# A change to a kernel

A Trainium2 kernel in raw Bass. Each change is traced through the code before it is run; then its result is given, and at the end why.

## The inputs

From the reference program:

~~~python
D_MODEL = 1024
BATCH = 1
SEQ = 512
DEPTH = 2
N_A = DEPTH // 2
N_B = DEPTH - N_A
N_VRES = max(N_A - 1, 0)
HEAD_DIM = 64
N_HEADS = D_MODEL // HEAD_DIM
D_FF = 4 * D_MODEL
DECAY_LORA = 64
AAA_LORA = 64
MV_LORA = 32
GATE_LORA = 160
Q_BLOCK = 128
N_MOD = 6
NORM_EPS = 1e-6
GN_EPS = 64e-5
L2_EPS = 1e-12
CTX_LEN = 256
GRID_W = 64
N_MIXERS = 2
EXPAND = 2
D_INNER = EXPAND * D_MODEL
MLSTM_HEADS = 4
MLSTM_HEAD_DIM = D_INNER // MLSTM_HEADS
CHUNK = 64
CONV_K = 3
FOURIER_GROUPS = 8
FOURIER_GROUP_DIM = D_INNER // FOURIER_GROUPS
N_MLSTM_LAYERS = (DEPTH + 1) // 2
N_FOURIER_LAYERS = DEPTH // 2
LAST_MLSTM = ((DEPTH - 1) // N_MIXERS) * N_MIXERS
EPS = 1e-6
H = MLSTM_HEADS
DH = MLSTM_HEAD_DIM
_drawn_inputs = setup_inputs
def setup_inputs(seed=0):
    out = dict(first_inputs(seed))
    for name, value in second_inputs(seed + 1).items():
        if name != "x":
            out[name + "_2"] = value
    return out
def setup_inputs(seed=0):
    import zlib
    import numpy as np
    out = dict(_drawn_inputs(seed))
    spreads = {}
    factors = {'rw_w1': 8.0,
     'rw_w2': 8.0,
     'rw_kk': 3.925,
     'rw_ka': 3.745,
     'rw_lnw': 4.175,
     'rw_lnb': 6.234,
     'kv_norm_g': 8.0,
     'kv_mod_b': 8.0,
     'kv_kg': 8.0,
     'fx_qg': 8.0,
     'm_conv_b_2': 2.97,
     'm_b_i_2': 8.0}
    for name, (base, spread) in spreads.items():
        noise = np.random.default_rng([zlib.crc32(name.encode()), seed]).standard_normal(out[name].shape)
        drawn = base * np.exp(spread * noise) if base else spread * noise
        out[name] = __import__('jax').numpy.asarray(drawn.astype(out[name].dtype))
    for name, factor in factors.items():
        out[name] = (out[name] * factor).astype(out[name].dtype)
    return out
~~~

## The kernel

This version passes the check below. Parts that the changes do not touch are left out, as marked.

~~~python
from contextlib import ExitStack
import numpy as np
import concourse.bass as bass
from concourse import mybir
F32 = mybir.dt.float32
F32R = mybir.dt.float32r
ACT = mybir.ActivationFunctionType
ALU = mybir.AluOpType
AX = mybir.AxisListType
ds = bass.ds
P = 128
T = 512
D = 1024
KT = D // P
# ... lines 15 to 17 left out
E2 = 2048
ET = E2 // P
CH = 64
NC = T // CH
BLK = 2048
RAW, SPL = 2, 2
COND_TURN = 12
# ... lines 25 to 31 stand in the diff
    return np.ascontiguousarray(np.asarray(v).reshape(-1, P).T)
def blocks(w, width=256, kt=8):
    w = np.asarray(w)
    rows, n = w.shape
    b = w.reshape(rows // (P * kt), kt, P, n // width, width).transpose(3, 0, 2, 1, 4)
    b = b.reshape(-1, P, kt * width)
    out = np.zeros((b.shape[0], P, BLK), w.dtype)
# ... lines 39 to 44 left out
def stream(x):
    def mlp(i):
        up, down = x["mlp_up"][i], x["mlp_down"][i]
# ... lines 48 to 71 left out
    seq += [("split", f"mlp0_{j}", b) for j, b in enumerate(mlp(0))]
# ... lines 73 to 79 left out
    seq += [("split", f"mlp1_{j}", b) for j, b in enumerate(mlp(1))]
    w_in = x["m_w_in_2"][0]
    wif = np.asarray(x["m_w_if_2"][0])
    for h in range(4):
        c = slice(512 * h, 512 * (h + 1))
# ... lines 85 to 104 left out
def vectors(x):
# ... lines 106 to 125 left out
    bias = np.zeros((P, 1), np.float32)
# ... lines 127 to 140 left out
    up, upi = same * (i[:, None] < i[None]), same * (i[:, None] <= i[None])
# ... lines 142 to 159 left out
def layout(x):
    seq = stream(x)
    vec, con = vectors(x), constants()
# ... lines 163 to 172 left out
    vat, cat = {}, {}
    for table, parts in ((vat, vec), (cat, con)):
# ... lines 175 to 185 left out
class Engine:
    def __init__(self, book, name):
        self.book, self.name, self.latest = book, name, None
        self.made, self.took = {}, {}
    def up(self, sem):
        self.made[sem] = self.made.get(sem, 0) + 1
        self.latest = sem
        return sem, 1
    def up16(self, sem):
        self.made[sem] = self.made.get(sem, 0) + 16
        self.latest = sem
        return sem, 16
# ... lines 198 to 201 left out
    def last(self):
        return self.latest, self.book.base.get(self.latest, 0) + self.made[self.latest]
    def need(self, sem, k=1):
        self.took[sem] = self.took.get(sem, 0) + k
        return sem, self.book.base.get(sem, 0) + self.took[sem]
# ... lines 207 to 212 left out
    def loop(self, e, n, body):
# ... lines 214 to 226 left out
        self.nc, self.ctx, self.base, self.sems = nc, ctx, {}, {}
        self.engines = [Engine(self, n) for n in ("pe", "act", "dve", "pool", "sp")]
    def sem(self, name):
        if name not in self.sems:
            self.sems[name] = self.ctx.enter_context(self.nc.semaphore(name))
        return self.sems[name]
# ... lines 233 to 237 left out
def program(nc, A, out, plan, vat, cat, stop=None):
    ctx = ExitStack()
    with ctx:
        book = Book(nc, ctx)
        PE, AC, VE, GP, SP = book.engines
        sem = book.sem
        def fixed(name, shape, dt=F32):
            return ctx.enter_context(nc.sbuf_tensor(name, shape, dt))
# ... lines 246 to 252 left out
        vec = fixed("vec_sb", [P, A["vec"].shape[1]])
# ... lines 254 to 267 left out
        def tiles(name, at, n=None, dt=F32, shape=None):
            shape = shape or [P, n, T]
            words = int(np.prod(shape[1:]))
            assert at * T + words <= NT * T, (name, at, words, NT)
            if name not in named:
                named[name] = nc.alloc_sbuf_tensor_at(name, shape, dt, offset=off0 + at * 2048)
            return named[name]
        ps = ctx.enter_context(nc.psum_tensor("ps", [P, 8, 512], F32))
        def V(name, i=None, n=1):
            at, width = vat[name]
            return vec[:, at:at + width] if i is None else vec[:, at + i:at + i + n]
        def C(name):
            at, width = cat[name]
            return con[:, at:at + width]
        ident, ones, head = C("ident"), C("ones"), C("head")
        raws = [kind for kind, _, n in plan for _ in range(n)]
        seqno, firsts, n_split, n_raw = [], {}, 0, 0
        for kind, name, n in plan:
# ... lines 286 to 300 left out
        def load_weights(sp, upto):
            upto = min(upto, len(raws))
            while sent["dma"] < upto:
# ... lines 304 to 313 left out
                def one(k, i):
# ... lines 315 to 327 left out
        def split_weights(pool, upto):
            upto = min(upto, n_split)
            while sent["pool"] < upto:
# ... lines 331 to 337 left out
                def one(k, i):
# ... lines 339 to 427 left out
        def norm_act(e, src, bank_no, shift=None, n=T, hi=None):
# ... lines 429 to 433 left out
            e.activation(rms[:, 0, :n], ps[:, bank_no, :n], ACT.Sqrt, bias=C("epsn"),
                         scale=1.0 / D).then_inc(*AC.up(sem("rms")))
            if hi is not None:
                for k in range(KT):
                    e.wait_ge(*AC.need(sem("scaled")))
                    e.activation(hi(k), nt[:, k % 2, :n], ACT.Identity,
                                 bias=shift(k)).then_inc(*AC.up(sem("rounded")))
        def norm_dve(e, src, gain, shift=None, n=T, hi=None, lo=None, plain=None):
# ... lines 442 to 496 left out
                def _(sp):
                    for j, b in enumerate(bufs):
                        n = int(np.prod(b.shape[1:]))
                        sp.dma_start(out[:, j * 4096:j * 4096 + n], b[:].rearrange("p k c -> p (k c)")).then_inc(*SP.up16(sem("dbg")))
                        sp.wait_ge(*SP.need(sem("dbg"), 16))
        x_sb = tiles("x", 0, KT)
# ... lines 503 to 506 left out
                sp.dma_start(vec[:], A["vec"]).then_inc(*SP.up16(sem("vec_loaded")))
# ... lines 508 to 514 left out
            def _(pool):
                for k, name in enumerate(LAGGED):
                    pool.memset(started[:, k:k + 1], 0.0).then_inc(*GP.up(sem(name)))
                split_weights(pool, ahead("mod0")[1])
            @block.scalar
            def _(act):
                act.wait_ge(*AC.need(sem("vec_loaded"), 16))
                act.activation(cact[:], V("c"), ACT.Silu).then_inc(*AC.up(sem("cond")))
                act.activation(cact3[:].rearrange("p c k -> p (c k)"), V("c3"),
                               ACT.Silu).then_inc(*AC.up(sem("cond")))
            @block.tensor
            def _(pe):
                pe.wait_ge(*PE.need(sem("cond"), 2))
                cond_blocks(pe, "mod0", cact[:].rearrange("p (k c) -> p k c", c=1), 1, ps[:, 7, :])
            @block.vector
            def _(dve):
                dve.wait_ge(w_cond, firsts["mod0"][1] + 8)
                dve.wait_ge(*VE.need(sem("vec_loaded"), 16))
                dve.tensor_tensor(mod[0][:, :16], ps[:, 7, :16], V("modb0", 0, 16), ALU.add).then_inc(*VE.up(sem("dve")))
# ... lines 534 to 537 left out
            def _(dve):
                dve.memset(hpad[:, :, 0:1], 0.0).then_inc(*VE.up(sem("dve")))
                gains(dve, 0, V("nmix0"), mod[0][:, 8:16])
                norm_dve(dve, lambda k: x_sb[:, k], lambda k: coef[:, 0, k:k + 1], lambda k: mod[0][:, k:k + 1],
                         plain=lambda k: hpad[:, k, 1:])
            @block.scalar
            def _(act):
                norm_act(act, lambda k: x_sb[:, k], 7)
            @block.tensor
            def _(pe):
                norm_pe(pe, 7)
# ... lines 549 to 557 left out
        with nc.Block() as block:
            names = ("wr", "w1", "a1", "wk", "wv", "w2a2", "g1")
            @block.sync
            def _(sp):
                load_weights(sp, ahead(*names)[0])
            @block.gpsimd
            def _(pool):
                split_weights(pool, ahead(*names)[1])
# ... lines 566 to 582 left out
            def _(dve):
# ... lines 584 to 604 left out
                for n in range(2):
                    rr = slice(64 * n, 64 * n + 64)
# ... lines 607 to 612 left out
            def _(act):
# ... lines 614 to 629 left out
                for n, func in enumerate((ACT.Tanh, ACT.Copy)):
                    rr = slice(64 * n, 64 * n + 64)
# ... lines 632 to 654 left out
        t1, t2, t3, t4 = (work(f"t{j}", shape=[P, T]) for j in range(1, 5))
# ... lines 656 to 683 left out
        with nc.Block() as block:
            @block.sync
            def _(sp):
                load_weights(sp, ahead("ada0c")[0])
# ... lines 688 to 716 left out
            def _(pe):
                n_act, n_dve = WKV_ACT, WKV_DVE
                def turn_of(e, i, conditions=COND_TURN):
# ... lines 720 to 874 left out
            def _(act):
# ... lines 876 to 878 left out
                def turn_of(e, i):
# ... lines 880 to 887 left out
                    for half in range(2):
# ... lines 889 to 892 left out
                        for name, to in (("BT", bt), ("AT", xav), ("KT", kt), ("A2", a2), ("A2T", a2t), ("AV", xav),
                                         ("A4", ad), ("A4T", adt), ("A8", a2), ("TD", a2t), ("M", ad), ("MT", adt),
                                         ("M2", a2), ("FG", fg)):
                            for g in range(2):
# ... lines 897 to 907 left out
                                if name in ("AT", "AV"):
                                    src = src.rearrange("p (c t) -> p c t", c=2)
# ... lines 910 to 922 left out
            def _(dve):
# ... lines 924 to 926 left out
                def turn_of(e, i):
                    b = wkv_bank
                    kx, rx, vx, wx, ax = (tile_of(z, i) for z in (k_sb, r_sb, v_sb, w_sb, a_sb))
                    def step(o, s=chain):
                        o.then_inc(*VE.up(s))
                        e.wait_ge(*VE.last())
# ... lines 933 to 953 left out
                    for half in range(2):
                        for h in range(2):
                            rr, tc = slice(64 * h, 64 * h + 64), slice(256 * half, 256 * half + 256)
# ... lines 957 to 966 left out
                        def src(name, g, n=256):
# ... lines 968 to 970 left out
                        def add(name, g, to, other):
# ... lines 972 to 1004 left out
                            taken(e.tensor_scalar(st[:, (c + 1) % 2], ps[:, b["S", half, c], :P], wc[:, tl:tl + 1],
                                                  None, ALU.mult))
# ... lines 1007 to 1046 left out
            def _(sp):
                load_weights(sp, ahead(*names)[0])
            @block.gpsimd
            def _(pool):
                split_weights(pool, ahead(*names)[1])
            @block.tensor
            def _(pe):
                block_of(pe, firsts["g2"][1], 0, sgh, sgl, 2, D)
                pe.wait_ge(*PE.need(sem("x_ready"), KT))
                linear(pe, "wo", hh, hl)
            @block.scalar
            def _(act):
                for k in range(KT):
                    act.wait_ge(*AC.need(acc_free[k % NACC]))
                    act.activation(hh[:, k], yg[:, k % 2], ACT.Copy).then_inc(*AC.up(sem("rounded")))
                act.dma_start(x_sb[:], A["xT"]).then_inc(*AC.up16(sem("x_again")))
# ... lines 1063 to 1100 left out
                def _(dve):
                    norm_dve(dve, lambda k: x_sb[:, k], lambda k: coef[:, gain_no, k:k + 1],
                             lambda k: shift[:, k:k + 1], hi=lambda k: hh[:, k], lo=lambda k: hl[:, k])
                @block.scalar
                def _(act):
                    norm_act(act, lambda k: x_sb[:, k], 7, lambda k: shift[:, k:k + 1], hi=lambda k: hh[:, k])
                @block.tensor
                def _(pe):
                    norm_pe(pe, 7)
# ... lines 1110 to 1118 left out
                def _(sp):
                    load_weights(sp, ahead(*names)[0])
                @block.gpsimd
                def _(pool):
                    split_weights(pool, ahead(*names)[1])
# ... lines 1124 to 1183 left out
            def _(sp):
                load_weights(sp, ahead(*names)[0])
            @block.gpsimd
            def _(pool):
                split_weights(pool, ahead(*names)[1])
            @block.tensor
            def _(pe):
                linear(pe, "kvk", hh, hl)
                block_of(pe, firsts["kvf"][1], 0, hh, hl, KT, P)
                for j in range(4):
                    tokens_of(pe, firsts["kvv"][1] + j, 0, hh, hl)
# ... lines 1195 to 1233 left out
            def _(sp):
                load_weights(sp, ahead("fq")[0])
            @block.gpsimd
            def _(pool):
                split_weights(pool, ahead("fq")[1])
            @block.tensor
            def _(pe):
                linear(pe, "fq", hh, hl)
# ... lines 1242 to 1256 left out
        with nc.Block() as block:
# ... lines 1258 to 1281 left out
            def _(act):
# ... lines 1283 to 1289 left out
                act.activation(qk_rms[:], ps[:, 5:7, :64], ACT.Sqrt, bias=C("epsn"),
                               scale=1.0 / 64).then_inc(*AC.up(sem("qk_rms")))
# ... lines 1292 to 1297 left out
            def _(dve):
                dve.wait_ge(*VE.need(sem("f_turned")))
                dve.tensor_copy(ftok[:], ps[:, 7, :64].rearrange("p (t h) -> p t h", h=16)).then_inc(*VE.up(sem("dve")))
                dve.wait_ge(*VE.need(sem("qk_rms")))
                dve.reciprocal(qk_rms[:], qk_rms[:]).then_inc(*VE.up(sem("qk_inverse")))
# ... lines 1303 to 1317 left out
        with nc.Block() as block:
            @block.tensor
            def _(pe):
# ... lines 1321 to 1326 left out
                def scores(e, i, n, free=None):
                    h, t = items[n]
                    rr = slice(64 * h, 64 * h + 64)
# ... lines 1330 to 1341 left out
                def values(e, i, h):
                    rr = slice(64 * h, 64 * h + 64)
# ... lines 1344 to 1350 left out
                def turn_of(e, i, more=True):
# ... lines 1352 to 1369 left out
            def _(act):
                def select(e, i):
                    for h in range(2):
                        src = ident[:16, ds(2 * i + h, 1)] if not isinstance(i, int) else ident[:16, 2 * i + h:2 * i + h + 1]
# ... lines 1374 to 1381 left out
                def turn_of(e, i, more=True):
# ... lines 1383 to 1399 left out
            def _(dve):
# ... lines 1401 to 1403 left out
                def step(e, o, s=chain):
                    o.then_inc(*VE.up(s))
                    e.wait_ge(*VE.last())
# ... lines 1407 to 1429 left out
                def gate(e, i, h):
                    rr = slice(64 * h, 64 * h + 64)
                    e.wait_ge(*VE.need(sem("o_done")))
                    step(e, e.tensor_tensor(otile[rr], ps[rr, 6], one_of(g_sb, i)[rr], ALU.mult), sem("o_gated"))
                def turn_of(e, i, more=True):
# ... lines 1435 to 1455 left out
            def _(sp):
                load_weights(sp, ahead("fo")[0])
            @block.gpsimd
            def _(pool):
                split_weights(pool, ahead("fo")[1])
            @block.tensor
            def _(pe):
                linear(pe, "fo", oh, ol)
            @block.vector
            def _(dve):
                add_to_x(dve, lambda m: mod[1][:, ds(16 + m, 1)])
# ... lines 1467 to 1474 left out
                def _(dve):
                    norm_dve(dve, lambda k: x[:, k], lambda k: g[:, k:k + 1],
                             plain=lambda k: out_tiles[:, k])
                @block.scalar
                def _(act):
                    norm_act(act, lambda k: x[:, k], 7)
                @block.tensor
                def _(pe):
                    norm_pe(pe, 7)
# ... lines 1484 to 1490 left out
        for src, gain_no, shift, part, n in ((x_sb, 5, ada0[:, 0, 0:8], LAT, T), (ctx_sb, 6, ada0[:, 1, 0:8],
                                                                                   slice(0, TX), TX)):
# ... lines 1493 to 1495 left out
                def _(dve):
                    norm_dve(dve, lambda k: src[:, k], lambda k: coef[:, gain_no, k:k + 1],
                             lambda k: shift[:, k:k + 1], n=n, hi=lambda k: h2h[:, k, part],
                             lo=lambda k: h2l[:, k, part])
                @block.scalar
                def _(act):
                    norm_act(act, lambda k: src[:, k], 7, lambda k: shift[:, k:k + 1], n=n, hi=lambda k: h2h[:, k, part])
                    if n == T:
                        act.dma_start(ctx_sb[:], A["cT"]).then_inc(*AC.up16(sem("ctx_loaded")))
                        act.wait_ge(*AC.last())
                @block.tensor
                def _(pe):
                    norm_pe(pe, 7, n=n)
# ... lines 1509 to 1515 left out
        d_s = nc.dram_tensor("d_s", (4, P, 6, T), F32, kind="Internal").ap()
        d_v = nc.dram_tensor("d_v", (4, P, 6, T), F32, kind="Internal").ap()
        d_x = nc.dram_tensor("d_x", (4, P, 4, T), F32, kind="Internal").ap()
        d_h = nc.dram_tensor("d_h", (4, P, 4, T), F32, kind="Internal").ap()
# ... lines 1520 to 1522 left out
        with nc.Block() as block:
            names = [f"{n}{h}" for n in ("xm", "q", "k", "gate") for h in range(4)]
            @block.sync
            def _(sp):
                load_weights(sp, ahead(*names)[0])
            @block.gpsimd
            def _(pool):
                split_weights(pool, ahead(*names)[1])
# ... lines 1531 to 1580 left out
            def _(act):
                for j in range(NACC):
                    act.activation(rowt[:, j:j + 1], con[:, 0:1], ACT.Copy).then_inc(*AC.up(acc_taken))
                def two_heads(e, i):
                    for h in range(2):
                        def read_out(dst, n, **kw):
                            b = bank()
                            e.wait_ge(*AC.need(acc_ready))
                            e.activation(dst, ps[:, b, :n], ACT.Copy, **kw).then_inc(*AC.up(acc_taken))
                        def silu(m):
                            e.wait_ge(*AC.need(sem("conv_done")))
                            bias = vec[:, ds(vat["convb"][0] + 4 * (2 * i + h) + m, 1)]
                            settle(e)
                            e.activation(xc[:, m % 2], xc[:, m % 2], ACT.Silu, bias=bias).then_inc(*AC.up(sem("silu")))
                            e.wait_ge(sem("silu"), book.base.get(sem("silu"), 0) + 4 * (2 * i + h) + m + 1)
                            e.dma_start(d_x[ds(2 * i + h, 1), :, m].rearrange("a p t -> (a p) t"),
                                        xc[:, m % 2, LAT]).then_inc(*AC.up16(sem(f"skip_sent{m % 2}")))
                            e.activation(xch[:, m], xc[:, m % 2], ACT.Copy).then_inc(*AC.up(sem("xc_high")))
                        for m in range(4):
                            for t0, n in spans:
                                read_out(xm[:, m, t0:t0 + n], n)
                            if m == 1 and (h or not isinstance(i, int)):
                                e.wait_ge(sem("v_sent"), book.base.get(sem("v_sent"), 0) + 16 * (2 * i + h))
# ... lines 1604 to 1606 left out
                        for to, f in ((qx, 1.0), (kx2, KS)):
                            for m in range(4):
                                for t0, n in spans:
                                    read_out(to[:, m, t0:t0 + n], n, scale=f)
# ... lines 1611 to 1613 left out
                        e.dma_start(d_v[ds(2 * i + h, 1)].rearrange("a p s t -> (a p) s t"),
                                    vsb[:]).then_inc(*AC.up16(sem("v_sent")))
                        if h or not isinstance(i, int):
                            e.wait_ge(sem("s_sent"), book.base.get(sem("s_sent"), 0) + 16 * (2 * i + h))
# ... lines 1618 to 1620 left out
                        e.dma_start(d_s[ds(2 * i + h, 1)].rearrange("a p s t -> (a p) s t"),
                                    ssb[:]).then_inc(*AC.up16(sem("s_sent")))
                AC.loop(act, 2, two_heads)
                act.wait_ge(sem("v_sent"), book.base[sem("v_sent")] + 64)
                act.wait_ge(sem("s_sent"), book.base[sem("s_sent")] + 64)
                act.wait_ge(sem("skip_sent0"), book.base[sem("skip_sent0")] + 128)
                act.wait_ge(sem("skip_sent1"), book.base[sem("skip_sent1")] + 128)
            @block.vector
            def _(dve):
# ... lines 1630 to 1632 left out
                def two_heads(e, i):
                    for h in range(2):
                        def conv(m):
                            at = vat["convw"][0] + 9 * (4 * (2 * i + h) + m)
                            e.wait_ge(*taken(i, h, 2 * m + 1))
                            if m >= 2 or h or not isinstance(i, int):
                                s_ = sem(f"skip_sent{m % 2}")
                                e.wait_ge(s_, book.base.get(s_, 0) + 16 * (2 * (2 * i + h) + m // 2))
                            first = [True]
                            def tap(kh, kw, dst, src, center=False):
                                w = vec[:, ds(at + 3 * kh + kw, 1)]
                                if not first[0]:
                                    e.wait_ge(*VE.last())
                                if center:
                                    o = e.tensor_scalar(dst, src, w, None, ALU.mult)
                                else:
                                    o = e.scalar_tensor_tensor(dst, src, w, dst, ALU.mult, ALU.add)
# ... lines 1650 to 1658 left out
                            for kh, kw in taps:
                                r0, r1 = max(0, 1 - kh), 8 - max(0, kh - 1)
                                c0, c1 = max(0, 1 - kw), 64 - max(0, kw - 1)
                                o = tap(kh, kw, yg_[:, r0:r1, c0:c1],
                                        zg[:, r0 + kh - 1:r1 + kh - 1, c0 + kw - 1:c1 + kw - 1])
# ... lines 1664 to 1678 left out
                        e.tensor_tensor(gacc[:, :TX], gacc[:, :TX], ps[:, 4, :TX], ALU.add).then_inc(*VE.up(chain))
                        e.tensor_tensor(gacc[:, LAT], gacc[:, LAT], ps[:, 5],
                                        ALU.add).then_inc(*VE.up(sem("gates_read")))
                        e.wait_ge(*VE.last())
                VE.loop(dve, 2, two_heads)
        gz, gl = tiles("gz", 55, shape=[P, TA]), tiles("gl", 57, shape=[P, TA])
        li, lf, bcum, gdir, mrun = (tiles(n, 59 + 3 * j, shape=[4, 2, TA]) for j, n in enumerate(
# ... lines 1686 to 1695 stand in the diff
                act.activation(gl[:], gz[:], ACT.Abs).then_inc(*AC.up(sem("gl")))
                act.wait_ge(*AC.last())
                act.activation(gl[:], gl[:], ACT.Exp, scale=-1.0).then_inc(*AC.up(sem("gl")))
                act.wait_ge(*AC.last())
                act.activation(gl[:], gl[:], ACT.Ln, bias=1.0).then_inc(*AC.up(sem("gl")))
            @block.vector
            def _(dve):
                def step(o, s=None):
                    o.then_inc(*VE.up(s or sem("dve")))
                    dve.wait_ge(*VE.last())
                step(dve.tensor_scalar(gz[:], gacc[:], V("bif", 0), None, ALU.add), sem("gz_ready"))
# ... lines 1707 to 1710 left out
                def ordered(dst, src, d, parts=((0, TX), (TX, TA))):
                    for a, b in parts:
                        view = src[:, a:b]
                        step(dve.tensor_copy(dst[:, a:b], view[:, ::-1] if d else view))
                for d in range(2):
                    ordered(li[:, d], gz[64 * d:64 * d + 4], d)
                    ordered(lf[:, d], gl[64 * d + 32:64 * d + 36], d)
                    step(dve.tensor_tensor_scan(bcum[:, d], one4[:], lf[:, d], 0.0, ALU.mult, ALU.add))
                    step(dve.tensor_tensor(gdir[:, d], li[:, d], bcum[:, d], ALU.subtract))
                    step(dve.tensor_tensor_scan(mrun[:, d], gdir[:, d], gdir[:, d], 0.0, ALU.max, ALU.max))
                    step(dve.tensor_tensor(li[:, d], bcum[:, d], mrun[:, d], ALU.add))
                    ordered(gnat[:, d], gdir[:, d], d)
                    for dst, src in ((nmax, mrun), (nm, li)):
                        view = src[:, d, LAT]
                        step(dve.tensor_scalar(dst[:, d], view[:, ::-1] if d else view, -1.0, None, ALU.mult),
                             sem("gate_rows"))
                dve.wait_ge(*VE.need(sem("g_turned")))
                dve.tensor_copy(gcol[:].rearrange("p d s h -> p (d s h)"), ps[:, 7, :48]).then_inc(*VE.up(sem("dve")))
            @block.tensor
            def _(pe):
                pe.wait_ge(*PE.need(sem("gate_rows"), 4))
                for d in range(2):
                    for s in range(6):
# ... lines 1734 to 1747 stand in the diff
            return (P * (s - 2), T) if d == 0 else (0, P * (s - 1))
        parts = [(s, d) for s in range(6) for d in range(2)]
        phase_start()
# ... lines 1751 to 1881 stand in the diff
        gt_, yz = tiles("gt_", 64, 4), tiles("yz", 68, 4)
        def gated(e, func, free=None):
            for j in range(4):
                b = bank()
                for w in free(j) if free else ():
                    e.wait_ge(*w)
                e.wait_ge(*AC.need(acc_ready))
                e.activation(gt_[:, j], ps[:, b], func).then_inc(*AC.up(acc_free[b]))
        phase_start()
        with nc.Block() as block:
            names = ("o",)
            @block.sync
            def _(sp):
# ... lines 1895 to 1901 stand in the diff
            @block.gpsimd
            def _(pool):
                split_weights(pool, ahead("o")[1])
            @block.tensor
            def _(pe):
                linear(pe, "o", h2h, h2l, tokens=((TX, T),))
            @block.scalar
            def _(act):
                AC.loop(act, 4, lambda e, i: gated(e, ACT.Sigmoid, lambda j: AC.again(sem(f"gt_used{j}"))))
            @block.vector
            def _(dve):
# ... lines 1913 to 1915 left out
                def four(e, i):
                    for j in range(4):
# ... lines 1918 to 1921 left out
                        e.scalar_tensor_tensor(y, one_of(skip_sb, 4 * i + j), vec[:, ds(vat["skip"][0] + 4 * i + j, 1)],
                                               y, ALU.mult, ALU.add).then_inc(*VE.up(sem("dve")))
                VE.loop(dve, 4, four)
        def silu_phase(name, xhi, xlo, **kw):
            phase_start()
            with nc.Block() as block:
                @block.sync
                def _(sp):
                    load_weights(sp, ahead(name)[0])
                @block.gpsimd
                def _(pool):
                    split_weights(pool, ahead(name)[1])
                @block.tensor
                def _(pe):
                    linear(pe, name, xhi, xlo, **kw)
                @block.scalar
                def _(act):
                    def four(e, i):
                        gated(e, ACT.Silu)
                        for j in range(4):
                            e.wait_ge(*AC.need(sem(f"gated{j}")))
                            settle(e)
                            e.activation(one_of(yh, 4 * i + j), yz[:, j], ACT.Copy).then_inc(*AC.up(sem("y_high")))
                    AC.loop(act, 4, four)
                @block.vector
                def _(dve):
# ... lines 1948 to 1957 left out
                    VE.loop(dve, 4, four)
        def wide_out(name, gate):
            phase_start()
            with nc.Block() as block:
                @block.sync
                def _(sp):
                    load_weights(sp, ahead(name)[0])
                @block.gpsimd
                def _(pool):
                    split_weights(pool, ahead(name)[1])
                @block.tensor
                def _(pe):
# ... lines 1970 to 1976 left out
                    PE.loop(pe, 2, pair)
                @block.vector
                def _(dve):
                    add_to_x(dve, gate)
# ... lines 1981 to 1983 left out
        wide_out("mo", lambda m: ada0[:, 0, ds(16 + m, 1)])
# ... lines 1985 to 1991 left out
        with nc.Block() as block:
# ... lines 1993 to 1996 left out
            def _(sp):
                sp.dma_start(dch[:].rearrange("p a c -> p (a c)"), A["dch"]).then_inc(*SP.up16(sem("dch_in")))
                sp.dma_start(dtok[:].rearrange("p a b c -> p (a b c)"), A["dtok"]).then_inc(*SP.up16(sem("dtok_in")))
                load_weights(sp, ahead("fu")[0])
            @block.gpsimd
            def _(pool):
                split_weights(pool, ahead("fu")[1])
# ... lines 2004 to 2043 left out
            def _(act):
                for j in range(NACC):
                    act.activation(rowt[:, j:j + 1], con[:, 0:1], ACT.Copy).then_inc(*AC.up(f_taken))
# ... lines 2047 to 2066 left out
            def _(sp):
                sp.dma_start(out, res[:]).then_inc(*SP.up16(sem("out_written")))
                sp.wait_ge(*SP.need(sem("out_written"), 16))
def kernel(**inputs):
# ... lines 2071 to 2073 left out
    arrays, plan, vat, cat = layout(x)
    nc = bacc.Bacc("TRN2", target_bir_lowering=False, num_devices=1)
    A = {n: nc.dram_tensor(n, a.shape, F32, kind="ExternalInput").ap() for n, a in arrays.items()}
# ... lines 2077 to 2081 left out
~~~

## The check

Each version is built for the chip and then run in the instruction-level simulator with its race detector on. The run must end, and the outputs must be finite and agree with the reference within bounds. A version can fail by a data race, a semaphore race, a deadlock, NaN or inf, wrong values, a read of memory that it has not written, or a refusal by the build. The simulator fills memory that was never written with NaN and refuses most reads of bytes that still belong to an earlier tile. The race detector takes semaphore waits and drains, with what follows from them, as order. Queue order serves between TensorE's matmuls and transposes, except in the row-tile case below; on another engine it does not order a compute instruction's write after an earlier compute instruction's read, whatever the distance. It also counts as data races, when nothing orders them, two engines on one PSUM bank and 32-partition quadrant, reads included; two matmuls from different row tiles of one tiling mode into one bank and quadrant; and two Pool instructions in which different Q7 cores both read or both write the same 16 partitions, the cores being counted from each operand's start partition. A wait on an engine's compute instruction covers its earlier compute instructions. Most reads of SBUF or PSUM bytes last written under another tensor's name are refused, padding included.

## Change 1, to the kernel above

~~~diff
--- before.py
+++ after.py
@@ -25,7 +25,7 @@
 NACC = 4
 LAGGED = (*(f"acc_free{b}" for b in range(NACC)), "mat_by_act", "mat_by_dve", "mid_ready", "qk_sum", "qk_sum",
           "o_gated", "gates_read", "v_sent", "s_sent", "skip_sent0",
-          "skip_sent1", "s_used", "v_used", "gt_used0", "gt_used1", "gt_used2", "gt_used3")
+          "skip_sent1", "gt_used0", "gt_used1", "gt_used2", "gt_used3")
 HALF = 0.6065306597126334
 NORM_EPS, GN_EPS = 1e-6, 64e-5
 def cols(v):
@@ -1686,10 +1686,16 @@
             ("li", "lf", "bcum", "gdir", "mrun")))
         one4 = tiles("one4", 50, shape=[4, TA])
         gnat = tiles("gnat", 32, shape=[4, 2, TA])
-        nmax, nm = tiles("nmax", 35, shape=[4, 2, T]), tiles("nm", 37, shape=[4, 2, T])
+        nrow = tiles("nrow", 35, shape=[36, 2, T])
+        nmax, nm = nrow[0:4], nrow[32:36]
+        d_keep = nc.dram_tensor("d_keep", (P, KT, T), F32, kind="Internal").ap()
         gcol = fixed("gcol", [P, 2, 6, 4])
         phase_start()
         with nc.Block() as block:
+            @block.sync
+            def _(sp):
+                sp.dma_start(d_keep, x_sb[:]).then_inc(*SP.up16(sem("x_kept")))
+                sp.wait_ge(*SP.need(sem("x_kept"), 16))
             @block.scalar
             def _(act):
                 act.wait_ge(*AC.need(sem("gz_ready")))
@@ -1734,14 +1740,14 @@
                         o = pe.transpose(ps[:, 7, 24 * d + 4 * s:24 * d + 4 * s + 4], gnat[:, d, P * s:P * s + P],
                                          ident[:4, :4])
                 o.then_inc(*PE.up(sem("g_turned")))
-        sld, vld = tiles("sld", 40, 6), tiles("vld", 46, 6)
-        swf, swr = tiles("swf", 52, 6), tiles("swr", 58, 6)
-        mb = tiles("mb", 64, 2)
-        em = tiles("em", 66, 2)
-        wt = tiles("wt", 68, 2)
-        hb = tiles("hb", 70, 4)
-        sel = tiles("sel", 39, shape=[4, T])
-        sw = (swf, swr)
+        sld, vld, pp = tiles("sld", 40, 6), tiles("vld", 46, 6), tiles("pp", 64, 6)
+        sw = tiles("swf", 52, 6), tiles("swr", 58, 6)
+        mb = tiles("mb", 32, 2)
+        em = tiles("em", 6, 2)
+        wt, hsq = tiles("wt", 4, 2), tiles("hsq", 38, 2)
+        dev = tiles("dev", 34, 1)
+        hb = tiles("hb0", 0, 4), tiles("hb1", 70, 4)
+        HM = 4
         def region(d, s):
             if s < 2:
                 return 0, T
@@ -1751,131 +1757,192 @@
         with nc.Block() as block:
             @block.sync
             def _(sp):
-                def turn_of(e, i):
-                    if not isinstance(i, int) or i:
-                        e.wait_ge(sem("s_used"), book.base.get(sem("s_used"), 0) + i)
-                    e.dma_start(sld[:], d_s[ds(i, 1)].rearrange("a p s t -> (a p) s t")).then_inc(*SP.up16(sem("s_in")))
-                    if not isinstance(i, int) or i:
-                        e.wait_ge(sem("v_used"), book.base.get(sem("v_used"), 0) + i)
-                    e.dma_start(vld[:], d_v[ds(i, 1)].rearrange("a p s t -> (a p) s t")).then_inc(*SP.up16(sem("v_in")))
-                SP.loop(sp, 4, turn_of)
+                for i in range(HM):
+                    if i:
+                        sp.wait_ge(*SP.need(sem("sw_ready"), len(parts)))
+                    sp.dma_start(sld[:], d_s[i]).then_inc(*SP.up16(sem("s_in")))
+                    for m in range(4):
+                        if i:
+                            sp.wait_ge(*SP.need(sem("h_done")))
+                        sp.dma_start(vld[:, :, P * m:P * m + P],
+                                     d_v[i, :, :, P * m:P * m + P]).then_inc(*SP.up16(sem(f"v_in{m}")))
             @block.tensor
             def _(pe):
-                def turn_of(e, i):
-                    for n in range(4):
-                        e.wait_ge(*PE.need(sem("sel_ready")))
-                        e.matmul(ps[:, n], ones[:4], sel[:], start=True, stop=True).then_inc(*PE.up(sem("spread")))
-                    for s, d in parts:
-                        t0, t1_ = region(d, s)
-                        e.wait_ge(*PE.need(sem("sw_ready")))
-                        o = e.matmul(ps[:, 4 + d, t0:t1_], ones, sw[d][:, s, t0:t1_], start=s == 0, stop=s == 5)
+                def spread(i, n):
+                    if n == 0 and i >= 2:
+                        pe.wait_ge(*PE.need(sem("h_dev")))
+                    if n >= 2 or (i == 1 and n == 0):
+                        pe.wait_ge(*PE.need(sem("spread_taken"), 1 if n else 2))
+                    rr = slice(32 * (n // 2), 32 * (n // 2) + 4)
+                    one = ident[rr, 32 * (n // 2) + i:32 * (n // 2) + i + 1].broadcast_to([4, P])
+                    pe.matmul(ps[:, 6 + n % 2], one, nrow[rr, n % 2], start=True, stop=True).then_inc(*PE.up(sem("spread")))
+                def sums(i, some):
+                    for s, d in some:
+                        t0, t1 = region(d, s)
+                        if i and (s, d) == (0, 0):
+                            pe.wait_ge(*PE.need(sem("den_abs"), 2))
+                        pe.wait_ge(*PE.need(sem("sw_ready")))
+                        o = pe.matmul(ps[:, 4 + d, t0:t1], ones, sw[d][:, s, t0:t1], start=s == 0, stop=s == 5)
                         if s == 5:
                             o.then_inc(*PE.up(sem("den")))
-                    e.wait_ge(*PE.need(sem("p_ready2"), 6))
-                    e.wait_ge(*PE.need(sem("v_in"), 16))
+                def values(m):
+                    pe.wait_ge(*PE.need(sem(f"v_in{m}"), 16))
+                    for s in range(6):
+                        if m == 0:
+                            pe.wait_ge(*PE.need(sem("p_ready2")))
+                        o = pe.matmul(ps[:, m], vld[:, s, P * m:P * m + P], pp[:, s], start=s == 0, stop=s == 5)
+                    o.then_inc(*PE.up(sem("h_done")))
+                for n in range(4):
+                    spread(0, n)
+                sums(0, parts)
+                for i in range(HM):
+                    more = i + 1 < HM
+                    if more:
+                        spread(i + 1, 0)
+                        spread(i + 1, 1)
+                    values(0)
+                    if more:
+                        spread(i + 1, 2)
+                        spread(i + 1, 3)
+                    values(1)
+                    if more:
+                        sums(i + 1, parts[:6])
+                    values(2)
+                    if more:
+                        sums(i + 1, parts[6:])
+                    values(3)
+                    pe.wait_ge(*(PE.need(sem("spread_taken"), 2) if more else PE.need(sem("h_dev"))))
                     for m in range(4):
-                        for s in range(6):
-                            t1_ = region(1, s)[1]
-                            o = e.matmul(ps[:, m, :t1_], vld[:, s, P * m:P * m + P], swr[:, s, :t1_], start=s == 0,
-                                         stop=s == 5)
-                            if t1_ < T:
-                                e.matmul(ps[:, m, t1_:], vld[:, s, P * m:P * m + P], swf[:, s, t1_:], start=False,
-                                         stop=False)
-                        o.then_inc(*PE.up(sem("v_used") if m == 3 else sem("h_done")))
-                    for m in range(4):
-                        e.wait_ge(*PE.need(sem("h_taken")))
-                        o = e.matmul(ps[:, 6], ones, hb[:, m], start=m == 0, stop=m == 3)
+                        pe.wait_ge(*PE.need(sem("h_taken")))
+                        o = pe.matmul(ps[:, 6], ones, hb[i % 2][:, m], start=m == 0, stop=m == 3)
                     o.then_inc(*PE.up(sem("h_sum")))
                     for m in range(4):
-                        e.wait_ge(*PE.need(sem("h_squared")))
-                        e.matmul(ps[:, 7], ones, wt[:, m % 2], start=m == 0,
-                                 stop=m == 3).then_inc(*PE.up(sem("h_square_used")))
-                PE.loop(pe, 4, turn_of)
+                        pe.wait_ge(*PE.need(sem("h_squared")))
+                        pe.matmul(ps[:, 7], ones, hsq[:, m % 2], start=m == 0,
+                                  stop=m == 3).then_inc(*PE.up(sem("h_square_used")))
             @block.scalar
             def _(act):
-                def turn_of(e, i):
-                    for n in range(4):
-                        e.wait_ge(*AC.need(sem("spread")))
-                        if n < 2:
-                            e.activation(mb[:, n], ps[:, n], ACT.Copy).then_inc(*AC.up(sem("spread_taken")))
-                        else:
-                            e.activation(em[:, n - 2], ps[:, n], ACT.Exp).then_inc(*AC.up(sem("spread_taken")))
-                    for n, (s, d) in enumerate(parts):
-                        t0, t1_ = region(d, s)
-                        e.wait_ge(*AC.need(sem("w_log")))
-                        e.activation(wt[:, n % 2, t0:t1_], wt[:, n % 2, t0:t1_],
-                                     ACT.Exp).then_inc(*AC.up(sem("w_exp")))
+                def spread_taken(n):
+                    act.wait_ge(*AC.need(sem("spread")))
+                    if n < 2:
+                        act.activation(mb[:, n], ps[:, 6 + n], ACT.Copy).then_inc(*AC.up(sem("spread_taken")))
+                    else:
+                        act.activation(em[:, n - 2], ps[:, 4 + n], ACT.Exp).then_inc(*AC.up(sem("spread_taken")))
+                def exps(a, b):
+                    for n in range(a, b):
+                        t0, t1 = region(parts[n][1], parts[n][0])
+                        act.wait_ge(*AC.need(sem("w_log")))
+                        act.activation(wt[:, n % 2, t0:t1], wt[:, n % 2, t0:t1], ACT.Exp).then_inc(*AC.up(sem("w_exp")))
+                def magnitudes():
                     for d in range(2):
-                        e.wait_ge(*AC.need(sem("den")))
-                        e.activation(mb[:, d], ps[:, 4 + d], ACT.Abs).then_inc(*AC.up(sem("den_abs")))
+                        act.wait_ge(*AC.need(sem("den")))
+                        act.activation(mb[:, d], ps[:, 4 + d], ACT.Abs).then_inc(*AC.up(sem("den_abs")))
+                def result(i, m):
+                    if m == 0 and i >= 2:
+                        act.wait_ge(*AC.need(sem("h_sent"), 16))
+                    act.wait_ge(*AC.need(sem("h_done")))
+                    act.activation(hb[i % 2][:, m], ps[:, m], ACT.Copy).then_inc(*AC.up(sem("h_taken")))
+                def send(i):
+                    act.wait_ge(*AC.need(sem("h_normed")))
+                    act.dma_start(d_h[i], hb[i % 2][:]).then_inc(*AC.up16(sem("h_sent")))
+                for n in range(4):
+                    spread_taken(n)
+                exps(0, 12)
+                magnitudes()
+                for i in range(HM):
+                    more = i + 1 < HM
+                    if more:
+                        act.wait_ge(*AC.need(sem("divisors")))
+                        spread_taken(0)
+                        spread_taken(1)
+                        exps(0, 4)
+                    result(i, 0)
+                    if more:
+                        act.wait_ge(*AC.need(sem("p_ready2"), 6))
+                        spread_taken(2)
+                        spread_taken(3)
+                        exps(4, 12)
+                    if i:
+                        send(i - 1)
+                    result(i, 1)
+                    result(i, 2)
+                    if more:
+                        magnitudes()
+                    result(i, 3)
                     for m in range(4):
-                        e.wait_ge(*AC.need(sem("v_used") if m == 3 else sem("h_done")))
-                        e.activation(hb[:, m], ps[:, m], ACT.Copy).then_inc(*AC.up(sem("h_taken")))
-                    for m in range(4):
-                        e.wait_ge(*AC.need(sem("h_centred")))
+                        act.wait_ge(*AC.need(sem("h_centred")))
                         if m >= 2:
-                            e.wait_ge(*AC.need(sem("h_square_used")))
-                        e.activation(wt[:, m % 2], hb[:, m], ACT.Square).then_inc(*AC.up(sem("h_squared")))
-                    e.wait_ge(*AC.need(sem("h_square_used"), 2))
-                    e.activation(mb[:, 0], ps[:, 7], ACT.Sqrt, bias=C("epsn"),
-                                 scale=1.0 / 512).then_inc(*AC.up(sem("h_dev")))
-                    e.wait_ge(*AC.need(sem("h_normed")))
-                    e.dma_start(d_h[ds(i, 1)].rearrange("a p m t -> (a p) m t"), hb[:]).then_inc(*AC.up16(sem("h_sent")))
-                    e.wait_ge(*AC.need(sem("h_sent"), 16))
-                AC.loop(act, 4, turn_of)
+                            act.wait_ge(*AC.need(sem("h_square_used")))
+                        act.activation(hsq[:, m % 2], hb[i % 2][:, m], ACT.Square).then_inc(*AC.up(sem("h_squared")))
+                    act.wait_ge(*AC.need(sem("h_square_used"), 2))
+                    act.activation(dev[:, 0], ps[:, 7], ACT.Sqrt, bias=C("epsn"),
+                                   scale=1.0 / 512).then_inc(*AC.up(sem("h_dev")))
+                send(HM - 1)
+                act.wait_ge(*AC.need(sem("h_sent"), 32))
             @block.vector
             def _(dve):
-                def turn_of(e, i):
-                    def step(o, s=None):
-                        o.then_inc(*VE.up(s or sem("dve")))
-                        e.wait_ge(*VE.last())
-                    for n in range(4):
-                        src = (nmax, nm)[n // 2][:, n % 2]
-                        step(e.tensor_scalar(sel[:], src, ident[:4, ds(i, 1)], None, ALU.mult), sem("sel_ready"))
-                        e.wait_ge(*VE.need(sem("spread_taken")))
-                    e.wait_ge(*VE.need(sem("s_in"), 16))
+                def step(o, s=None):
+                    o.then_inc(*VE.up(s or sem("dve")))
+                    dve.wait_ge(*VE.last())
+                def weights(i):
+                    dve.wait_ge(*VE.need(sem("spread_taken"), 2))
+                    dve.wait_ge(*VE.need(sem("s_in"), 16))
                     def log_weight(n):
                         s, d = parts[n]
-                        t0, t1_ = region(d, s)
-                        e.tensor_scalar(wt[:, n % 2, t0:t1_], mb[:, d, t0:t1_], gcol[:, d, s, ds(i, 1)], 0.0, ALU.add,
-                                        ALU.min).then_inc(*VE.up(sem("w_log")))
+                        t0, t1 = region(d, s)
+                        dve.tensor_scalar(wt[:, n % 2, t0:t1], mb[:, d, t0:t1], gcol[:, d, s, i:i + 1], 0.0, ALU.add,
+                                          ALU.min).then_inc(*VE.up(sem("w_log")))
                     log_weight(0)
                     for n, (s, d) in enumerate(parts):
-                        t0, t1_ = region(d, s)
+                        t0, t1 = region(d, s)
                         if n + 1 < len(parts):
                             log_weight(n + 1)
-                        e.wait_ge(*VE.need(sem("w_exp")))
+                        dve.wait_ge(*VE.need(sem("w_exp")))
                         if s >= 2:
                             diag = slice(P * (s - 2), P * (s - 1))
-                            step(e.tensor_tensor(wt[:, n % 2, diag], wt[:, n % 2, diag], C(("fwd", "rev")[d]), ALU.mult))
-                        step(e.tensor_tensor(sw[d][:, s, t0:t1_], wt[:, n % 2, t0:t1_], sld[:, s, t0:t1_], ALU.mult),
+                            step(dve.tensor_tensor(wt[:, n % 2, diag], wt[:, n % 2, diag], C(("fwd", "rev")[d]), ALU.mult))
+                        step(dve.tensor_tensor(sw[d][:, s, t0:t1], wt[:, n % 2, t0:t1], sld[:, s, t0:t1], ALU.mult),
                              sem("sw_ready"))
+                def divisors():
+                    dve.wait_ge(*VE.need(sem("spread_taken"), 2))
                     for d in range(2):
-                        e.wait_ge(*VE.need(sem("den_abs")))
-                        step(e.tensor_tensor(em[:, d], em[:, d], mb[:, d], ALU.max))
-                        step(e.reciprocal(em[:, d], em[:, d]), sem("s_used") if d else None)
+                        dve.wait_ge(*VE.need(sem("den_abs")))
+                        step(dve.tensor_tensor(em[:, d], em[:, d], mb[:, d], ALU.max))
+                        step(dve.reciprocal(em[:, d], em[:, d]), sem("divisors") if d else None)
+                def divided(last_values):
+                    if last_values:
+                        dve.wait_ge(*VE.need(sem("h_done"), 4))
                     for s in range(6):
-                        for d in range(2):
-                            t0, t1_ = region(d, s)
-                            e.tensor_tensor(sw[d][:, s, t0:t1_], sw[d][:, s, t0:t1_], em[:, d, t0:t1_],
-                                            ALU.mult).then_inc(*VE.up(sem("dve")))
-                        e.wait_ge(*VE.last())
-                        both = slice(0, T) if s < 2 else slice(P * (s - 2), P * (s - 1))
-                        e.tensor_tensor(swr[:, s, both], swr[:, s, both], swf[:, s, both],
-                                        ALU.add).then_inc(*VE.up(sem("p_ready2")))
-                    e.wait_ge(*VE.need(sem("h_sum")))
+                        f0, r1 = region(0, s)[0], region(1, s)[1]
+                        step(dve.tensor_tensor(pp[:, s, f0:], sw[0][:, s, f0:], em[:, 0, f0:], ALU.mult))
+                        if f0:
+                            dve.tensor_tensor(pp[:, s, :f0], sw[1][:, s, :f0], em[:, 1, :f0],
+                                              ALU.mult).then_inc(*VE.up(sem("dve")))
+                        step(dve.tensor_tensor(sw[1][:, s, f0:r1], sw[1][:, s, f0:r1], em[:, 1, f0:r1], ALU.mult))
+                        dve.tensor_tensor(pp[:, s, f0:r1], pp[:, s, f0:r1], sw[1][:, s, f0:r1],
+                                          ALU.add).then_inc(*VE.up(sem("p_ready2")))
+                def normed(i):
+                    dve.wait_ge(*VE.need(sem("h_dev")))
+                    step(dve.reciprocal(dev[:, 0], dev[:, 0]))
                     for m in range(4):
-                        e.scalar_tensor_tensor(hb[:, m], ps[:, 6], -1.0 / 512, hb[:, m], ALU.mult,
-                                               ALU.add).then_inc(*VE.up(sem("h_centred")))
-                    e.wait_ge(*VE.need(sem("h_dev")))
-                    step(e.reciprocal(mb[:, 1], mb[:, 0]))
+                        o = dve.scalar_tensor_tensor(hb[i % 2][:, m], hb[i % 2][:, m], V("lnw2", 4 * i + m),
+                                                     dev[:, 0], ALU.mult, ALU.mult)
+                        o.then_inc(*VE.up(sem("h_normed") if m == 3 else sem("dve")))
+                weights(0)
+                divisors()
+                for i in range(HM):
+                    divided(i > 0)
+                    if i:
+                        normed(i - 1)
+                    if i + 1 < HM:
+                        weights(i + 1)
+                        divisors()
+                    dve.wait_ge(*VE.need(sem("h_sum")))
                     for m in range(4):
-                        o = e.scalar_tensor_tensor(hb[:, m], hb[:, m], vec[:, ds(vat["lnw2"][0] + 4 * i + m, 1)],
-                                                   mb[:, 1], ALU.mult, ALU.mult)
-                        if m == 3:
-                            o.then_inc(*VE.up(sem("h_normed")))
-                    e.wait_ge(*VE.last())
-                VE.loop(dve, 4, turn_of)
+                        dve.scalar_tensor_tensor(hb[i % 2][:, m], ps[:, 6], -1.0 / 512, hb[i % 2][:, m], ALU.mult,
+                                                 ALU.add).then_inc(*VE.up(sem("h_centred")))
+                    dve.wait_ge(*VE.last())
+                normed(HM - 1)
         y_sb = tiles("y_sb", 32, 16)
         skip_sb = tiles("skip_sb", 48, 16)
         yh, yl = tiles("yh", 48, 16, F32R), tiles("yl", 32, 16, F32R)
@@ -1895,7 +1962,9 @@
                 for h in range(4):
                     sp.dma_start(y_sb[:, 4 * h:4 * h + 4], d_h[h]).then_inc(*SP.up16(sem(f"y_in{h}")))
                     sp.dma_start(skip_sb[:, 4 * h:4 * h + 4], d_x[h]).then_inc(*SP.up16(sem(f"skip_in{h}")))
+                sp.dma_start(x_sb[:], d_keep).then_inc(*SP.up16(sem("x_back")))
                 load_weights(sp, ahead("o")[0])
+                sp.wait_ge(*SP.need(sem("x_back"), 16))
                 for h in range(4):
                     sp.wait_ge(*SP.need(sem(f"y_in{h}"), 16))
                     sp.wait_ge(*SP.need(sem(f"skip_in{h}"), 16))
~~~

### Trace

1. Hunks in order.
 - LAGGED loses `s_used` and `v_used`.
 - `nrow` [36,2,T] at 35 replaces `nmax`/`nm`, which become rows 0:4 and 32:36. `d_keep` is new, and SP saves `x_sb` (`x_kept`).
 - Tiles move: `pp` 64-69, `mb` 32-33, `em` 6-7, `wt` 4-5, `hsq` 38-39, `dev` 34, `hb0` 0-3, `hb1` 70-73.
 - The four-head loop is unrolled and pipelined on SP, PE, ACT and DVE. Spreads use banks 6/7, denominators 4/5, values 0-3, and head sums and squares 6/7.
 - Phase "o" reloads `x_sb` from `d_keep` (`x_back`).

2. Aliasing of x. `em`, `wt` and `hb0` lie on tiles 0-7, which belong to `x_sb`. The save is issued in the gate block and SP waits `sem("x_kept"), 16` there, so it ends before the next block writes these tiles. The reload `sp.dma_start(x_sb[:], d_keep)` writes all [P,8,512] under the `x_sb` name, with a wait on `x_back` inside the same block. The last sends of `hb` are awaited: ACT takes `h_sent` 16 at i=2, 32 at i=3, and 64 at the end. The printed reader of x afterwards is `add_to_x` in `wide_out`, a later block.

3. Other aliases. `nrow` is 1024 words, tiles 35-36. `gnat` is 1536 words, tiles 32-34, so the two do not meet. `mb` and `dev` lie on `gnat`, which the previous block's PE finished reading. `hsq` at 38-39 is clear of `nrow`, `dev` and `sld` at 40. `pp` ends at 69 and `hb1` starts at 70. Rows 4 to 31 of `nrow` are never written. Are they read? Spread takes `nrow[rr, n % 2]` with rr 0:4 or 32:36, both written by the gate-row `tensor_scalar`s. That output starts at partition 32 from an input at 0, one input only, so there is no two-input quadrant matter.

4. Spread operands. The stationary is `ident[rr, 32*(n//2)+i]` broadcast to 128 columns: for n=2, i=1, rows 32:36 of column 33, a one at row 33. Output is `nrow[33, 0]` on every partition, the `nm` row of head 1. Both operands start at partition 32, a legal row tile, and the column step is 0 elements.

5. Could row tiles 0 and 32 meet in a bank? Bank 6 gets n=0 from row tile 0 and n=2 from row tile 32. PE's `spread_taken` target is 1 before n=2 and 2 before n=3, so ACT has already read the first result. Before `spread(1,0)` it is 4, covering both second reads. In trip 0 it goes 5, 6, then 8 before the head sum. In trip 1 `spread(2,0)` waits `h_dev` 1, then 9, 10, 12. Trip 2: `h_dev` 2, then 13, 14, 16. Trip 3: `h_dev` 3 before the sum, head 2's. `h_dev` follows `h_squared`, which follows all four `h_centred`, so DVE's reads of bank 6 and ACT's read of bank 7 are both over.

6. Banks 0-5. Values of head i+1 come after four `h_taken` of head i on PE. `sums` at (0,0) for i>0 waits `den_abs` 2i, head i-1's reads. The interleaved start in banks 4 and 5 clears each bank only; the s=0 region is 0..512 for both directions, so every column starts fresh.

7. `mb`. ACT overwrites it for head i+1 after `divisors` i+1, which follows the DVE logs and both max operations. The Abs write follows twelve `w_log` waits, after every log read `mb`. `em` for head i+1 follows `p_ready2` 6(i+1), and a wait on a DVE instruction covers its earlier reads.

8. `pp` arithmetic. For s=3: f0=128, r1=256. `pp[128:]` is forward, `pp[:128]` is reverse, and the diagonal 128:256 gets forward plus scaled reverse. For s<2, f0=0 and r1=512, the sum everywhere. This equals the old pair of matmuls over `swr` and `swf`, and every column of `pp` is written before `p_ready2`. Overwriting `pp` at i>=1 waits `h_done` 4i.

9. Same-engine write after read on DVE: `divided(0)` ends with an unwaited add that reads `sw[1]`, then `weights(1)` rewrites sw. Is it ordered? `weights(1)` writes sw only after a `w_exp`. ACT's exp waited a `w_log` issued after that add, so the order follows. For i>=1 `normed` also has a stepped reciprocal. PE's reads of `sw` precede DVE's in-place multiply through den, `den_abs`.

10. `hb` and `hsq`. `result(2,0)` writes `hb0` after `h_sent` 16, and `send(0)` waited `h_normed` 1. PE's reads ended before `h_sum`, and ACT's squares were covered by `h_square_used`. `hsq` m>=2 waits one use each and the last two are taken before `h_dev`, four per head. `dev` is rewritten only after `h_centred` of the next head, which DVE issues after `normed`.

11. SP loads. `sld` for i waits `sw_ready` 12i; each `vld` quarter waits one `h_done`, and quarter m is read only by `values(m)`. Each quarter has its own `v_in{m}`, so no two loads in flight share one. `h_sent` has sends 2 and 3 possibly together, but the only later wait asks for 64, the full sum; the Trainium skill's warning about shared DMA counts concerns partial targets.

12. Deadlock, trip 0. ACT: `divisors` 1, takes head 1's n=0,1 (PE had `spread_taken` 4), exps 0-3, then `result(0,0)`. DVE runs `divided(0)` and then `weights(1)`, needing `spread_taken` 6 and `s_in` 32; SP issues that load before any `h_done` wait. ACT finishes exps 4-11 before `result(0,1)`; PE's sums before `values(2)` and `values(3)` therefore get their `sw_ready`. Magnitudes precede `result(0,3)`, matching PE. DVE finishes `divisors(1)` before `h_sum`.

13. Deadlock, trips 1 and 3. `normed(0)` needs `h_dev` 1, set at the end of ACT's trip 0, and precedes `weights(2)`, which ACT's exps need. In trip 3 ACT skips to `result(3,0)`, then `send(2)` on `h_normed` 3 from `normed(2)` after `divided(3)`; PE's `h_dev` 3 already exists. Last `send(3)` follows `normed(3)`.

14. The removed LAGGED names appear in no remaining changed line. The width of `started` stands in left-out lines, so nothing more can be drawn from it.

15. No fault emerged. The riskiest access is reuse of banks 6 and 7 by spreads of two row tiles and by head sums, closed by the `spread_taken` waits and `h_dev`. What remains uncertain is the builder's handling of the broadcast stationary operand. The forecast is a pass.

Verdict before the run: it passes the check (chance of passing: 83 in 100).

### Result

The version passed the check.

## Why change 1 passed

A near version failed with a data race:

~~~text
PsumBankConflict: PSUM bank conflict (core 0): PE WRITE(ps) and the earlier Activation READ(ps) both use PSUM bank 6, partitions 0-31, and nothing orders them: the earlier instruction is Activation instruction #1428 and engine PE is only synchronized with Activation instructions through #1427.
Prior Instruction I-15000 : ACT Activation wait:S[spread]>=5 out=[dt.float32@mb_14584_set:[[1024, 128], [1, 512]]] in=[dt.float32@ps_set+3072:[[4096, 128], [1, 512]], 0, 1, 0] func=ActivationFunctionType.Copy  update:S[spread_taken]++1
[cut]
~~~

From that version to this one:

~~~diff
--- before.py
+++ after.py
@@ -1772,6 +1772,6 @@
                     if n == 0 and i >= 2:
                         pe.wait_ge(*PE.need(sem("h_dev")))
-                    if n >= 2:
-                        pe.wait_ge(*PE.need(sem("spread_taken")))
+                    if n >= 2 or (i == 1 and n == 0):
+                        pe.wait_ge(*PE.need(sem("spread_taken"), 1 if n else 2))
                     rr = slice(32 * (n // 2), 32 * (n // 2) + 4)
                     one = ident[rr, 32 * (n // 2) + i:32 * (n // 2) + i + 1].broadcast_to([4, P])
~~~

The place most easily broken is the reuse of banks 6 and 7, where each engine's semaphore target is a running total. The `spread_taken` target must reach the read of the same bank's previous contents. The deciding line is `if n >= 2 or (i == 1 and n == 0):` with `1 if n else 2`. PE's targets become 1 and 2 for head 0, 4 before `spread(1, 0)`, then 5 and 6, so `spread(1, 2)` waits for ACT's fifth read.

Without it, `spread(1, 2)` asks only for 3, head 0's `n=2`. The message fits: the ACT Copy with `S[spread]>=5`, reading `ps+3072` (6 x 512) into `mb`, is head 1's `n=0`. The PE write is likely `spread(1, 2)`; the printed part does not name it. Its `values(0)` wait on `p_ready2` reaches ACT only through the Abs pair, just before that Copy, which matches #1427 against #1428.

At `spread(1, 0)` itself the wait mainly keeps the count, since `sums(0, parts)` already waited for `sw_ready`, behind ACT's four head-0 reads. Later heads keep the step: 8, 9, 10, 12, 13, 14, 16.

The rule, that two engines on one bank and quadrant need an order, comes from the message and the Trainium skill's PSUM page.

On a chip. No chip run of this version is shown, and a pass in the simulator leaves that open.

The trace in hindsight. Step 5 decided it: it counted the `spread_taken` targets through every trip (1, 2, 4, 5, 6, 8, 9, 10, 12, 13, 14, 16) and gave 4 before `spread(1,0)`, the target set by the wait that the near version lacks. The recount agrees, as it does for `h_dev` 1, 2, 3, for `den_abs` 2i and for `h_sent` 16, 32, 64. The pass settles step 15's doubt about the builder and the broadcast stationary operand. It also settles for this check step 14, which rested on the left-out width of `started`.

To carry over. When a pipelined rewrite reuses PSUM banks under semaphore targets that accumulate per engine, recount each target against the exact read it must cover in the second trip, because one skipped wait makes every later target too low.
